# A change to a kernel

A Trainium2 kernel in raw Bass. Each change is traced through the code before it is run; then its result is given, and at the end why.

## The inputs

From the reference program:

~~~python
D_MODEL = 1024
BATCH = 1
SEQ = 512
DEPTH = 2
DEC_BATCH = 8
DEC_SEQ = 4
PAST_LEN = 1024
PAGE_SIZE = 128
N_META = 16
CHUNK = 128
M_HEADS = 4
M_DK = 128
M_DV = 128
F_HEADS = 8
F_DH = 64
R_HEADS = 4
R_DK = 128
R_DV = 128
ROPE_BASE = 10000.0
LRU_WIDTH = 512
LRU_BLOCKS = 8
LRU_BDIM = LRU_WIDTH // LRU_BLOCKS
LRU_C = 8.0
CONV_W = 4
D_FF = ((8 * D_MODEL // 3 + 255) // 256) * 256
EVEN_COLS = (M_HEADS * M_DK, M_HEADS * M_DK, M_HEADS * M_DV, M_HEADS * M_DV, M_HEADS, M_HEADS,
             F_HEADS * F_DH, F_HEADS * F_DH, F_HEADS * F_DH, F_HEADS)
ODD_COLS = (R_HEADS * R_DK, R_HEADS * R_DK, R_HEADS * R_DV, R_HEADS * R_DV, LRU_WIDTH, LRU_WIDTH)
MIX_EVEN = M_HEADS * M_DV + F_HEADS * F_DH
MIX_ODD = R_HEADS * R_DV + LRU_WIDTH
EPS = 1e-6
kernel_name = "hybrid_mlstm_fox_retnet_rglru_decode_step"
~~~

The reference program's inputs, by name, type and shape:

~~~text
x_prompt: float32 [1, 512, 1024]
x_sample: float32 [8, 4, 1024]
cache_fox_k: float32 [80, 128, 8, 64]
cache_fox_v: float32 [80, 128, 8, 64]
cache_fox_logf: float32 [80, 128, 8]
state_mlstm_C: float32 [8, 4, 128, 128]
state_mlstm_n: float32 [8, 4, 128]
state_mlstm_m: float32 [8, 4]
state_ret_S: float32 [8, 4, 128, 128]
state_lru_h: float32 [8, 512]
state_lru_conv: float32 [8, 3, 512]
page_table: int32 [8, 8]
meta_tokens: float32 [16, 1024]
w_in_even: float32 [1024, 3600]
b_mlstm_i: float32 [4]
b_mlstm_f: float32 [4]
b_fox_f: float32 [8]
w_out_even: float32 [1024, 1024]
w_in_odd: float32 [1024, 3072]
ret_ln_g: float32 [4, 128]
conv_w: float32 [4, 512]
conv_b: float32 [512]
lru_wa: float32 [8, 64, 64]
lru_ba: float32 [512]
lru_wx: float32 [8, 64, 64]
lru_bx: float32 [512]
lru_lambda: float32 [512]
w_out_odd: float32 [1024, 1024]
norm_g: float32 [2, 4, 1024]
ffn_wg: float32 [2, 1024, 2816]
ffn_wu: float32 [2, 1024, 2816]
ffn_wd: float32 [2, 2816, 1024]
~~~

## The kernel

This version passes the check below. Parts that the changes do not touch are left out, as marked.

~~~python
from contextlib import ExitStack
import numpy as np
import concourse.bass as bass
from concourse import mybir
F32 = mybir.dt.float32
F32R = mybir.dt.float32r
I32 = mybir.dt.int32
ALU = mybir.AluOpType
ACT = mybir.ActivationFunctionType
AX_X = mybir.AxisListType.X
D = 1024
KC = D // 128
# ... lines 13 to 22 left out
FC = FF // 128
# ... lines 24 to 31 left out
BLK = [(0, 128), (128, 128), (256, 128), (384, 128), (512, 16), (TP, NS)]
SB = 5
RANGES = [(0, 256), (256, T)]
# ... lines 35 to 79 left out
def hybrid_decoder(nc, io):
# ... lines 81 to 85 left out
    def stage_semaphores():
        used = []
        def new(name):
            sems[name] = sems.get(name, 0) + 1
            used.append(nc.alloc_semaphore(name=f"{name}_{sems[name]}"))
            return used[-1]
# ... lines 92 to 127 left out
    w_full = [sem("w_full_even"), sem("w_full_odd")]
# ... lines 129 to 158 left out
    def send(sp, unit, slot, u):
        for dst, src in unit(slot, u):
            sp.dma_start(dst, src).then_inc(w_full[slot], 16)
    def prefetch(sp, unit):
        for slot in range(2):
# ... lines 164 to 167 left out
        high, low = pieces
# ... lines 169 to 189 left out
    def project(unit, loads, iters, kc, x, dst, first, pieces, then=None, silu=None, beside=None, normed=False,
                scaled=False, split=False, following=None,
                pe_first=None, act_first=None, dve_first=None, act_last=None, dve_last=None, dve_after=None, bank_free=None):
        whole = kc == KC
        kp = kc if whole else kc // 2
        high, low = pieces
# ... lines 196 to 201 left out
        for slot in range(2):
# ... lines 203 to 210 left out
        next_high, next_low, _ = splitters(following[0], following[1], pieces, following[2]) if following else (None,) * 3
# ... lines 212 to 357 left out
        for _ in range(times):
# ... lines 359 to 407 left out
    def norm(o, post, pre, sq, dst=None, upcoming=None, beside=None, pool_work=None):
# ... lines 409 to 495 left out
    up = [gate_up_unit(io["ffn_wg"][l], io["ffn_wu"][l]) for l in range(2)]
    down = [down_unit(io["ffn_wd"][l]) for l in range(2)]
# ... lines 498 to 510 left out
        for r0, n, src in ((0, 64, io["norm_g"].rearrange("l n (k p) -> (l n k) p", p=128)),
                           (CONVW, 16, io["conv_w"].rearrange("j (k p) -> (j k) p", p=128)),
                           (CONVB, 4, io["conv_b"].rearrange("(k p) -> k p", p=128)),
                           (LBA, 4, io["lru_ba"].rearrange("(k p) -> k p", p=128)),
                           (LBX, 4, io["lru_bx"].rearrange("(k p) -> k p", p=128)),
                           (LLAM, 4, io["lru_lambda"].rearrange("(k p) -> k p", p=128)),
# ... lines 517 to 519 left out
        for dst, name in ((tri_ts, "tri_ts"), (tri_st, "tri_st"), (small, "small"), (smask, "smask")):
# ... lines 521 to 545 left out
    def page_numbers(b, engine=mybir.EngineType.SP):
        _, pages = nc.values_load_multi_w_load_instructions(
            page_ids[0:1, bass.ds(b * PAGES, PAGES)], engines=[engine], min_val=0, max_val=NPHYS - 1)
# ... lines 549 to 687 left out
        src = row[4][0:4, :]
# ... lines 689 to 723 left out
        at = ((b * 4 + hd // 2) * 3 + hd % 2) * FD
# ... lines 725 to 728 left out
        for dst, src in pairs:
# ... lines 730 to 805 left out
    S = [flat(mv)[:, 1200:2228], over_rows[:, 0:PAST + TS]]
# ... lines 807 to 818 left out
        _, pages = nc.values_load_multi_w_load_instructions(
            step_ids[0:1, bass.ds(4 * s, 4)], engines=[mybir.EngineType.SP], min_val=0, max_val=NPHYS - 1)
# ... lines 821 to 843 left out
        at = 128 * (s % 4)
# ... lines 845 to 1090 left out
        ebuf, _ = bufs
# ... lines 1092 to 1360 left out
        nc.scalar.activation(S[g], S[g], ACT.Exp, bias=st[:, 1:2], scale=1.0, accum_out=st[:, 2:3]).then_inc(s_x2, 1)
# ... lines 1362 to 1368 left out
    FR = [(0, 256), (256, TP)]
# ... lines 1370 to 1544 left out
    def close_layer(layer, units):
# ... lines 1546 to 1550 left out
        new, close_sems = stage_semaphores()
# ... lines 1552 to 1555 left out
        HF = (T - T0) // 2
        HALVES = [slice(T0, T0 + HF), slice(T0 + HF, T)]
        LIVE = slice(T0, T)
        def at(name, col, shape, dt=F32):
            names[name] = names.get(name, 0) + 1
            return nc.alloc_sbuf_tensor_at(f"{name}_{names[name]}", shape, dt, offset=base + 4 * col)
        if not last_layer:
# ... lines 1563 to 1581 left out
            TURNS = [(conv_in[:, c * 128:(c + 1) * 128], us[:, c, :, 0:3]) for c in range(4)] + [(h0_in[:, :], h0)]
# ... lines 1583 to 1591 left out
        hid_h = [at("hidden_high_a", 0, [128, FC, HF], F32R), at("hidden_high_b", 26912, [128, FC, HF], F32R)]
# ... lines 1593 to 1599 stand in the diff
        B11, B21 = block_at("b11", 1120, 0, 1120), block_at("b21", 3360, 2240, 3360)
# ... lines 1601 to 1607 stand in the diff
        S1, S2 = (ring[:, slot, 2048:2560] for slot in range(2))
        S3, S4 = at("w_sum_3", 40352, [128, 512]), at("w_sum_4", 13328, [128, 512])
        p1, p16, p7 = (at(n, 13840 + 280 * i, [128, HF]) for i, n in enumerate(("first_product", "products_1_6", "product_7")))
        GROUPS = [(0, 4), (4, 8), (8, 12), (12, 16), (16, 20), (20, 22)]
        w_h, w_l = at("w_high", 6160, [128, 2, 1408], F32R), at("w_low", 8976, [128, 2, 1408], F32R)
# ... lines 1613 to 1624 left out
# ... lines 1625 to 1631 stand in the diff
        hid_done = new("hidden")
        block_ready, block_by_pool, block_high, block_low = (new(n) for n in (
# ... lines 1634 to 1641 stand in the diff
             "first_half", "out_sum", "out_root", "post_normed", "residual", "x_high", "x_low", "h_squared",
             "h_squares_added", "h_sum", "h_root"))
        next_hi, next_lo, f_half, f_evac, f_sq, f_acc = (new(n) for n in (
# ... lines 1645 to 1648 left out
        W = sent[0]
# ... lines 1650 to 1653 left out
        def upto(i, slot, per, n, ahead=0):
# ... lines 1655 to 1661 stand in the diff
# ... lines 1662 to 1667 left out
        def up_raw(slot, p):
            return ring[:, slot, p * 1024:(p + 1) * 1024]
        def down_raw(slot, p):
            return ring[:, slot, p * 1408:(p + 1) * 1408]
        with nc.Block() as block:
            @block.sync
            def _(sp):
# ... lines 1675 to 1679 left out
                def when_split(count):
                    for p in range(2):
                        sp.wait_ge(w_lo[p], count)
                for u in (2, 3):
                    when_split(u - 1)
                    send(sp, units[0], u % 2, u)
# ... lines 1686 to 1704 stand in the diff
                    for b, (t0, n) in enumerate(BLK):
# ... lines 1706 to 1709 left out
# ... lines 1710 to 1716 stand in the diff
                    sp.wait_ge(next_lo, 2 * slot + 2)
                    send(sp, units[1], slot, UNITS[2 + slot])
                sp.wait_ge(used[1], DOWN_END + 2)
                sp.dma_start(rope, io["c_rope"]).then_inc(rope_full, 16)
# ... lines 1721 to 1727 stand in the diff
                        for a, name in enumerate(("lru_wa", "lru_wx")):
# ... lines 1729 to 1732 left out
# ... lines 1733 to 1739 stand in the diff
            @block.tensor
            def _(pe):
# ... lines 1742 to 1798 left out
                def first_tiles(nn, fh, fl, x, parts, ready, hsum):
# ... lines 1800 to 1818 left out
                    for k in range(KC):
# ... lines 1820 to 1829 stand in the diff
                    last.then_inc(used[p], 1)
                def product(i, slot, j):
# ... lines 1832 to 1839 left out
# ... lines 1840 to 1879 stand in the diff
                    wh, wl = chunks(w_h[:, p, :], 11), chunks(w_l[:, p, :], 11)
# ... lines 1881 to 1891 left out
# ... lines 1892 to 1912 stand in the diff
                        if k == 10:
                            last.then_inc(used[p], 1)
                first_down_tile()
                down_tile(0, 1)
                with pe.Fori(0, 2) as i:
                    for slot in range(2):
# ... lines 1919 to 1930 stand in the diff
                    mm(banks[1][:, 0:HF], ones[:, :], sq_o[:, HALVES[0]], start=False, stop=True).then_inc(o_sum, 1)
                down_piece(7, 1, 0, (1,), sum_first_half).then_inc(used[0], 1)
                down_piece(7, 1, 1, (1,)).then_inc(used[1], 1)
# ... lines 1934 to 1952 left out
                def turn(j):
# ... lines 1954 to 1960 left out
                    else:
                        n = dst.shape[0]
                        for c in range(4):
                            last = mm(bank[0:n, c * 128:(c + 1) * 128], src[c], ident[:, :], start=True, stop=True,
                                      is_transpose=True)
# ... lines 1966 to 1973 stand in the diff
                                    k == 0, k == KC - 1)
# ... lines 1975 to 1987 stand in the diff
            def _(act):
                def high(dst, src, p):
                    nc.scalar.copy(dst, src).then_inc(w_hi[p], 1)
# ... lines 1991 to 2053 left out
                def silu_of(i, slot):
                    act.wait_ge(tile_evac[2 * slot], i + 1)
                    nc.scalar.activation(silu[:, slot, LIVE], silu[:, slot, LIVE], ACT.Silu).then_inc(silu_act[slot], 1)
# ... lines 2057 to 2070 stand in the diff
                        act.wait_ge(sum_34, upto(i, slot, 2, 1))
                    if j == 6:
                        act.wait_ge(sum_34, upto(i, slot, 2, 2))
# ... lines 2074 to 2095 stand in the diff
                    return banks[3 * slot][:, 0:HF]
                def y_bank(slot):
                    return banks[3 * slot + 1][:, 0:HF]
                def product_1(i, slot):
                    act.wait_ge(pc_used, upto(i, slot, 7, 1))
                    nc.scalar.copy(p1[:, :], x_bank(slot)).then_inc(kept, 1)
                def products_1_6(i, slot):
                    act.wait_ge(pc_used, upto(i, slot, 7, 3))
                    if i is not None or slot:
                        act.wait_ge(added, upto(i, slot, 3, 3, -1))
                    nc.scalar.copy(p16[:, :], x_bank(slot)).then_inc(kept, 1)
                def product_7_and_gate(i, slot):
                    act.wait_ge(pc_used, upto(i, slot, 7, 4))
                    nc.scalar.copy(p7[:, :], y_bank(slot)).then_inc(kept, 1)
                    act.wait_ge(added, upto(i, slot, 3, 1))
                    half = silu[:, slot, HALVES[0]]
                    nc.scalar.activation(half, half, ACT.Silu).then_inc(gated, 1)
                def second_gate(i, slot):
                    act.wait_ge(pc_used, upto(i, slot, 7, 7))
                    nc.scalar.activation(silu[:, slot, HALVES[1]], x_bank(slot), ACT.Silu).then_inc(gated, 1)
# ... lines 2116 to 2122 left out
                def unit_by_scalar(i, slot):
                    product_1(i, slot)
                    next_piece(i, slot, 0)
                    next_piece(i, slot, 1)
                    products_1_6(i, slot)
                    next_piece(i, slot, 2)
                    product_7_and_gate(i, slot)
                    for j in (3, 4, 5):
                        next_piece(i, slot, j)
                    second_gate(i, slot)
                    next_piece(i, slot, 6)
# ... lines 2134 to 2142 left out
                    next_piece(None, 0, j)
# ... lines 2144 to 2153 stand in the diff
                    nc.scalar.copy(hid_h[e][:, c0:c1, :], hid[e][:, c0:c1, :]).then_inc(hid_high[e], 1)
# ... lines 2155 to 2189 stand in the diff
                    nc.scalar.activation(acc_o[:, LIVE] if first else sq_o[:, LIVE], o_, ACT.Square).then_inc(f_sq, 1)
# ... lines 2191 to 2199 stand in the diff
                        down_turn(i, slot)
# ... lines 2201 to 2226 left out
                def in_high(i, q):
                    p = q % 2
# ... lines 2229 to 2235 stand in the diff
                    if p == 0:
                        act.wait_ge(w_full[0], W_NEXT + 32)
                    act.wait_ge(used[p], DOWN_END)
                    high(chunks(w_h[:, p, 0:1024]), ring[:, 0, 0:2048].rearrange("p (k a n) -> p k a n", k=KC, a=2)[:, :, p], p)
                normalise(1, (layer + 1, 0), lambda a, k: n_b[:, k, 0] if a else n_h[:, k], lambda a, k: sq_n[k][:, :], in_first)
                for n in range(4, 24):
                    if n + 2 < 24:
# ... lines 2243 to 2249 stand in the diff
                        bank, dst = banks[4 + j % 4], TURNS[j][1]
                        if j < 4:
                            src = bank[:, 0:24].rearrange("p (b j) -> p b j", j=3)
                        else:
                            src = bank[:, 0:32] if j == 4 else bank[0:dst.shape[0], :]
                        nc.scalar.copy(dst, src).then_inc(turned_copied, 1)
            @block.vector
            def _(dve):
                v = nc.vector
                def low(dst, src, high_, p, count):
                    dve.wait_ge(w_hi[p], count)
                    v.tensor_tensor(dst, src, high_.bitcast(F32), ALU.subtract).then_inc(w_lo[p], 1)
# ... lines 2262 to 2322 left out
                def up_low(slot, p, count):
                    low(u_l[p][:, :], up_raw(slot, p), u_h[p][:, :], p, count)
                def up_evac(i, q):
                    slot, p = q // 2, q % 2
                    dve.wait_ge(used[p], i * 2 + (5 + slot))
# ... lines 2328 to 2334 stand in the diff
                                               banks[2 * q + a][:, 0:HF], ALU.mult)
                    last.then_inc(tile_evac[q], 1)
                def scaled(b, k0, a):
# ... lines 2338 to 2340 left out
                    last.then_inc(block_ready, 1)
# ... lines 2342 to 2353 stand in the diff
                    v.tensor_tensor(chunks(S1, 4), a21, a22, ALU.add).then_inc(sum_12, 1)
                    dve.wait_ge(sum_12, upto(i, slot, 2, 1))
                    v.tensor_tensor(chunks(S2, 4), chunks(S1, 4), a11, ALU.subtract).then_inc(sum_12, 1)
# ... lines 2357 to 2368 left out
                    v.reciprocal(rstd[:, HALVES[a]], rstd[:, HALVES[a]])
# ... lines 2370 to 2405 stand in the diff
                    dve.wait_ge(kept, upto(i, slot, 3, 3))
                    v.tensor_tensor(hid_at(hid[1], i, slot), p7[:, :], x_bank(slot), ALU.add).then_inc(added, 1)
                def first_up_sum(i, slot):
                    dve.wait_ge(pc_used, upto(i, slot, 7, 6))
                    v.tensor_tensor(hid_at(hid[0], i, slot), p16[:, :], banks[3 * slot + 1][:, 0:HF], ALU.add).then_inc(added, 1)
                def unit_by_vector(i, slot):
                    after = (i, 1) if slot == 0 else (0 if i is None else i + 1, 0)
                    w_sums(*after)
                    piece_low(*after, 0)
                    gate_sum(i, slot)
                    for j in (1, 2, 3):
                        piece_low(*after, j)
                    second_up_sum(i, slot)
                    piece_low(*after, 4)
                    first_up_sum(i, slot)
                    piece_low(*after, 5)
# ... lines 2422 to 2428 stand in the diff
                    piece_low(None, 1, j)
                second_up_sum(None, 0)
                piece_low(None, 1, 4)
                first_up_sum(None, 0)
# ... lines 2433 to 2472 stand in the diff
                            dve.wait_ge(f_acc, i * 2 + (slot - 1))
# ... lines 2474 to 2492 left out
                def in_low(slot, p, count):
                    low(chunks(w_l[:, p, 0:1024]), in_raw(slot, p), chunks(w_h[:, p, 0:1024]), p, count)
# ... lines 2495 to 2508 stand in the diff
# ... lines 2509 to 2538 left out
# ... lines 2539 to 2547 stand in the diff
# ... lines 2548 to 2552 left out
            def _(pool):
                g = nc.gpsimd
                def scaled_hidden(u):
                    i, slot = u // 2, u % 2
                    pool.wait_ge(tile_evac[2 * slot + 1], i + 1)
                    for a in range(2):
                        last = g.tensor_tensor(hid[a][:, u, :], silu[:, slot, HALVES[a]], rstd[:, HALVES[a]], ALU.mult)
                    last.then_inc(hid_done, 1)
                def block_to_low(b, n, count):
                    pool.wait_ge(block_high, n)
                    pool.wait_ge(block_ready, count)
                    g.tensor_tensor(b[2][:, :, :], b[0][:, :, :], b[1][:, :, :].bitcast(F32),
# ... lines 2565 to 2571 stand in the diff
# ... lines 2572 to 2576 left out
                def gated_hidden(i, slot):
                    pool.wait_ge(added, upto(i, slot, 3, 3))
                    pool.wait_ge(gated, upto(i, slot, 2, 2))
                    for a in range(2):
# ... lines 2581 to 2598 stand in the diff
                gated_hidden(None, 0)
                w_sum_4(0, 0)
# ... lines 2601 to 2620 stand in the diff
                        raw = ring[:, t // 2, 0:2048].rearrange("p (k a n) -> p k a n", k=KC, a=2)[:, :, t % 2]
                        g.tensor_tensor(chunks(g_l[:, t, :]), raw, chunks(g_h[:, t, :]).bitcast(F32),
# ... lines 2623 to 2630 stand in the diff
# ... lines 2631 to 2842 left out
    before = list(tr_n)
# ... lines 2844 to 2878 left out
~~~

## The check

Each version is built for the chip and then run in the instruction-level simulator with its race detector on. The run must end, and the outputs must be finite and agree with the reference within bounds. A version can fail by a data race, a semaphore race, a deadlock, NaN or inf, wrong values, a read of memory that it has not written, or a refusal by the build. The simulator fills memory that was never written with NaN and refuses most reads of bytes that still belong to an earlier tile. The race detector takes semaphore waits and drains, with what follows from them, as order. Queue order serves between TensorE's matmuls and transposes, except in the row-tile case below; on another engine it does not order a compute instruction's write after an earlier compute instruction's read, whatever the distance. It also counts as data races, when nothing orders them, two engines on one PSUM bank and 32-partition quadrant, reads included; two matmuls from different row tiles of one tiling mode into one bank and quadrant; and two Pool instructions in which different Q7 cores both read or both write the same 16 partitions, the cores being counted from each operand's start partition. A wait on an engine's compute instruction covers its earlier compute instructions. Most reads of SBUF or PSUM bytes last written under another tensor's name are refused, padding included.

## Change 1, to the kernel above

~~~diff
--- before.py
+++ after.py
@@ -1593,7 +1593,7 @@
         hid_l = [at("hidden_low_a", 20752, [128, FC, HF], F32R), at("hidden_low_b", 33072, [128, FC, HF], F32R)]
         hid = [at("hidden_a", 20752, [128, FC, HF]), at("hidden_b", 33072, [128, FC, HF])]
         u_h = [at("up_w_high", 9232 + 1024 * p, [128, 1024], F32R) for p in range(2)]
-        u_l = [at("up_w_low", 21872 + 1024 * p, [128, 1024], F32R) for p in range(2)]
+        u_l = [at("up_w_low", 22432 + 1024 * p, [128, 1024], F32R) for p in range(2)]
         def block_at(name, raw, high_, low_):
             return (at(name, raw, [128, 4, HF]), at(name + "_high", high_, [128, 4, HF], F32R),
                     at(name + "_low", low_, [128, 4, HF], F32R))
@@ -1601,7 +1601,7 @@
         T1, T2, T3 = (block_at("t1", 31392, 30272, 31392), block_at("t2", 26912, 4480, 26912),
                       block_at("t3", 29152, 28032, 29152))
         T4, B22 = block_at("t4", 37552, 16272, 17392), block_at("b22", 25040, 18512, 19632)
-        B12 = at("b12", 23920, [128, 4, HF])
+        B12 = at("b12", 36432, [128, 4, HF])
         RIGHT = (B11, B21, T2, T3, T1, T4, B22)
         pc_h = [at("piece_high", 6160 + 1024 * j, [128, 512], F32R) for j in range(7)]
         pc_l = [at("piece_low", 6672 + 1024 * j, [128, 512], F32R) for j in range(7)]
@@ -1625,7 +1625,7 @@
         sq_n = [at("next_squares", col, [128, HF]) for col in (*range(4096, 6056, HF), 24848)]
         acc_n = at("next_square_sum", 25128, [128, T])
         yt = at("tokens_out", 0, [128, 6, D])
-        UP_END, DOWN_END = 8, 16
+        UP_END, DOWN_END = 10, 18
         w_hi, w_lo, used = ([new(n) for _ in range(2)] for n in ("w_high", "w_low", "piece_used"))
         tile_evac = [new("tile_evacuated") for _ in range(4)]
         silu_act = [new("silu") for _ in range(2)]
@@ -1634,8 +1634,8 @@
             "x_block", "x_block_by_gpsimd", "x_block_high", "x_block_low"))
         sum_12, sum_34, pc_high, pc_low, pc_used, kept, added, gated = (new(n) for n in (
             "w_sums_1_2", "w_sums_3_4", "w_piece_high", "w_piece_low", "w_piece_used", "products_kept", "products_added", "gated"))
-        hid_high, hid_low_a, hid_low_b = ([new(n) for _ in range(k)] for n, k in (
-            ("hidden_high", 2), ("hidden_low_a", 1), ("hidden_low_b", 2)))
+        hid_high, hid_low = ([new(n) for _ in range(k)] for n, k in (
+            ("hidden_high", 2), ("hidden_low", 2)))
         (first_full, first_hi, first_lo, mix_h, mix_l, o_evac, o_evac_b, o_sq, o_acc, half_done, o_sum, o_root, y_done, h_done, xh_done, xl_done,
          h_sq, h_acc, h_sum, h_root) = (new(n) for n in (
              "first_w", "first_w_high", "first_w_low", "mix_high", "mix_low", "out_copied", "out_copied_by_scalar", "out_squared", "out_squares_added",
@@ -1655,7 +1655,7 @@
             m = slot + ahead
             return m * per + n if i is None else i * (2 * per) + ((2 + m) * per + n)
         def hid_at(t, i, slot):
-            c = 4 + slot
+            c = 6 + slot
             return t[:, c, :] if i is None else t[:, bass.ds(i * 2 + (2 + c), 1), :].rearrange("p a t -> p (a t)")
         def raw_of(slot):
             w = ring[:, slot, 0:2048].rearrange("p (a k n) -> p a k n", a=2, k=2)
@@ -1686,19 +1686,20 @@
                 for u in (2, 3):
                     when_split(u + 1)
                     send(sp, up[layer], u % 2, u)
-                for u in (4, 5):
+                for u in (4, 5, 6, 7):
                     when_split(u + 1)
                     send(sp, up[layer], u % 2, u)
-                with sp.Fori(0, 8) as i:
+                with sp.Fori(0, 7) as i:
                     for slot in range(2):
                         sp.wait_ge(pc_low, i * 14 + (7 * slot + 7))
-                        send(sp, up[layer], slot, i * 2 + (6 + slot))
-                sp.wait_ge(pc_low, 7 * 18)
-                for slot in range(2):
-                    send(sp, down[layer], slot, slot)
+                        send(sp, up[layer], slot, i * 2 + (8 + slot))
+                sp.wait_ge(pc_low, 7 * 15 + 5)
+                send(sp, down[layer], 0, 0)
+                sp.wait_ge(pc_low, 7 * 16)
+                send(sp, down[layer], 1, 1)
                 with sp.Fori(0, 3) as i:
                     for slot in range(2):
-                        when_split(i * 2 + (7 + slot))
+                        when_split(i * 2 + (9 + slot))
                         send(sp, down[layer], slot, i * 2 + (2 + slot))
                 if last_layer:
                     yp = io["y_prompt"][0]
@@ -1710,7 +1711,7 @@
                     sp.wait_ge(y_stored, 16 * len(BLK))
                     return
                 for slot in range(2):
-                    when_split(13 + slot)
+                    when_split(15 + slot)
                     send(sp, units[1], slot, UNITS[slot])
                     sp.dma_start(decays[slot], io["c_decay"][:, slot, :]).then_inc(decay_in, 16)
                 for slot in range(2):
@@ -1721,7 +1722,7 @@
                 sp.dma_start(conv_in, io["state_lru_conv"].rearrange("b j n -> (b j) n")).then_inc(lru_in, 16)
                 sp.dma_start(h0_in[:, :], io["state_lru_h"].rearrange("b (k p) -> (b k) p", p=128)).then_inc(lru_in, 16)
                 for s in range(4, 12):
-                    when_split(11 + s)
+                    when_split(13 + s)
                     send(sp, units[1], s % 2, UNITS[s])
                     if s == 5:
                         sp.wait_ge(lru_zero, 1)
@@ -1733,7 +1734,7 @@
                 for i in range(2):
                     sp.dma_start(decays[2 + i], io["c_decay"][:, 2 + i, :]).then_inc(decay_in, 16)
                 for slot in range(2):
-                    when_split(23 + slot)
+                    when_split(25 + slot)
                     send(sp, units[2], slot, slot)
                 sp.wait_ge(lru_w, 16 * 4)
                 sp.wait_ge(decay_in, 16 * 4)
@@ -1820,10 +1821,10 @@
                         first_products(nn, fw, x, k, 1, (3,))
                 first_tiles(0, f_h, f_l, lambda a, k: (x_h[:, k, HALVES[a]], x_l[:, k, HALVES[a]]), (acc, sq[6], sq[7]),
                             (o_sq, 16), acc_h)
-                for q in range(4):
-                    p = q % 2
-                    pe.wait_ge(w_lo[p], 5 + q // 2)
-                    pe.wait_ge(tile_evac[q], 1)
+                for n in range(8):
+                    q, p = n % 4, n % 2
+                    pe.wait_ge(w_lo[p], 5 + n // 2)
+                    pe.wait_ge(tile_evac[q], 1 + n // 4)
                     wh, wl = chunks(u_h[p][:, :]), chunks(u_l[p][:, :])
                     for k in range(KC):
                         last = both(q, wh[:, k], wl[:, k], x_of(x_h, k), x_of(x_l, k), k == 0, k == KC - 1)
@@ -1840,40 +1841,40 @@
                     last.then_inc(pc_used, 1)
                 def seven_products(i, slot):
                     first = i is None
+                    def right_block(count):
+                        if first and slot == 0:
+                            pe.wait_ge(block_low, count)
                     if first and slot == 0:
-                        pe.wait_ge(tile_evac[0], 2)
-                        pe.wait_ge(tile_evac[1], 2)
-                        pe.wait_ge(block_by_pool, 2)
+                        pe.wait_ge(tile_evac[0], 3)
+                        pe.wait_ge(tile_evac[1], 3)
                     elif first:
-                        pe.wait_ge(tile_evac[2], 2)
+                        pe.wait_ge(tile_evac[2], 3)
                     else:
                         pe.wait_ge(gated, upto(i, slot, 2, 2, -2))
+                    right_block(1)
                     product(i, slot, 0)
-                    if first and slot == 0:
-                        pe.wait_ge(block_by_pool, 3)
+                    right_block(2)
                     product(i, slot, 1)
                     pe.wait_ge(kept, upto(i, slot, 3, 1))
-                    if first and slot == 0:
-                        pe.wait_ge(block_low, 2)
+                    right_block(3)
                     product(i, slot, 2)
                     if not first:
                         pe.wait_ge(added, upto(i, slot, 3, 3, -2))
-                    elif slot == 0:
-                        pe.wait_ge(block_by_pool, 4)
+                    right_block(4)
                     product(i, slot, 3)
                     pe.wait_ge(kept, upto(i, slot, 3, 2))
+                    right_block(5)
                     product(i, slot, 4)
                     pe.wait_ge(kept, upto(i, slot, 3, 3))
                     if first and slot == 0:
-                        pe.wait_ge(block_low, 3)
+                        pe.wait_ge(block_by_pool, 1)
                     product(i, slot, 5)
                     pe.wait_ge(added, upto(i, slot, 3, 2))
-                    if first and slot == 0:
-                        pe.wait_ge(block_low, 4)
+                    right_block(6)
                     product(i, slot, 6)
                 for slot in range(2):
                     seven_products(None, slot)
-                with pe.Fori(0, 8) as i:
+                with pe.Fori(0, 7) as i:
                     for slot in range(2):
                         seven_products(i, slot)
                 def down_piece(m, slot, p, halves, between=None):
@@ -1892,21 +1893,21 @@
                     return last
                 def down_tile(i, slot):
                     for p in range(2):
-                        pe.wait_ge(w_lo[p], i * 2 + (7 + slot))
+                        pe.wait_ge(w_lo[p], i * 2 + (9 + slot))
                         if p == 0:
-                            pe.wait_ge(tile_evac[2 * slot], i + 2)
+                            pe.wait_ge(tile_evac[2 * slot], i + 3)
                         down_piece(i, slot, p, (0, 1)).then_inc(used[p], 1)
                 def first_down_tile():
-                    pe.wait_ge(added, 3 * 18)
-                    pe.wait_ge(gated, 2 * 18)
+                    pe.wait_ge(added, 3 * 15)
+                    pe.wait_ge(gated, 2 * 15)
                     for kk in range(FC):
                         p, k = kk // 11, kk % 11
                         if k == 0:
-                            pe.wait_ge(w_lo[p], 7)
+                            pe.wait_ge(w_lo[p], 9)
                         for n, (c0, _) in enumerate(GROUPS):
                             if c0 == kk:
-                                pe.wait_ge(hid_low_a[0], n + 1)
-                                pe.wait_ge(hid_low_b[n // 3], n % 3 + 1)
+                                for e in range(2):
+                                    pe.wait_ge(hid_low[e], n + 1)
                         wh, wl = chunks(w_h[:, p, :], 11), chunks(w_l[:, p, :], 11)
                         last = both(0, wh[:, k], wl[:, k], [t[:, kk, :] for t in hid_h], [t[:, kk, :] for t in hid_l],
                                     kk == 0, kk == FC - 1)
@@ -1919,12 +1920,12 @@
                         down_tile(i + 1, slot)
                 down_tile(3, 0)
                 for p in range(2):
-                    pe.wait_ge(w_lo[p], 14)
-                pe.wait_ge(tile_evac[2], 5)
+                    pe.wait_ge(w_lo[p], 16)
+                pe.wait_ge(tile_evac[2], 6)
                 down_piece(7, 1, 0, (0,))
                 down_piece(7, 1, 1, (0,)).then_inc(f_half, 1)
                 def sum_first_half():
-                    pe.wait_ge(tile_evac[0], 6)
+                    pe.wait_ge(tile_evac[0], 7)
                     pe.wait_ge(f_acc, 6)
                     mm(banks[1][:, 0:HF], ones[:, :], acc_o[:, HALVES[0]], start=True, stop=False)
                     pe.wait_ge(f_sq, 8)
@@ -1966,8 +1967,8 @@
                     last.then_inc(turned, 1)
                 for n in range(4, 24):
                     p, t = n % 2, in_tile(n)
-                    pe.wait_ge(w_lo[p], 13 + n // 2)
-                    pe.wait_ge(tile_evac[t], (6, 2, 5, 2)[t] + (1 if n < 8 else 2 + (n - 8) // 2))
+                    pe.wait_ge(w_lo[p], 15 + n // 2)
+                    pe.wait_ge(tile_evac[t], (7, 3, 6, 3)[t] + (1 if n < 8 else 2 + (n - 8) // 2))
                     wh, wl = piece(p)
                     for k in range(KC):
                         last = both(t, wh[:, k], wl[:, k], [n_h[:, k], n_b[:, k, 0]], [n_l[:, k], n_b[:, k, 1]],
@@ -1975,13 +1976,13 @@
                     last.then_inc(used[p], 1)
                     if n == 10:
                         pe.wait_ge(lru_in, 32)
-                        pe.wait_ge(tile_evac[2], 7)
-                        pe.wait_ge(tile_evac[3], 4)
+                        pe.wait_ge(tile_evac[2], 8)
+                        pe.wait_ge(tile_evac[3], 5)
                     if n == 14:
                         pe.wait_ge(rotated, 8)
                     if n == 17:
-                        pe.wait_ge(tile_evac[0], 6 + 2 + 4)
-                        pe.wait_ge(tile_evac[1], 2 + 2 + 4)
+                        pe.wait_ge(tile_evac[0], 7 + 2 + 4)
+                        pe.wait_ge(tile_evac[1], 3 + 2 + 4)
                     for j in TURNS_AT.get(n, ()):
                         turn(j)
             @block.scalar
@@ -2057,14 +2058,14 @@
                 def block_to_high(b, n, ready, count):
                     act.wait_ge(ready, count)
                     nc.scalar.copy(b[1][:, :, :], b[0][:, :, :]).then_inc(block_high, 1)
-                def third_up_high(p):
+                def later_up_high(u, p):
                     if p == 0:
-                        act.wait_ge(w_full[1], W + 32 + 32)
-                    act.wait_ge(used[p], 7)
-                    high(u_h[p][:, :], up_raw(1, p), p)
+                        act.wait_ge(w_full[u % 2], W + 32 + 32 * (u // 2))
+                    act.wait_ge(used[p], u + 4)
+                    high(u_h[p][:, :], up_raw(u % 2, p), p)
                 def piece_high(i, slot, j):
                     if j == 0:
-                        act.wait_ge(w_full[slot], W + 32 + 64 if i is None else i * 32 + (W + 32 + 96))
+                        act.wait_ge(w_full[slot], W + 32 + 96 if i is None else i * 32 + (W + 32 + 128))
                     if j == 2:
                         act.wait_ge(sum_12, upto(i, slot, 2, 2))
                     if j == 3:
@@ -2074,22 +2075,28 @@
                     src = piece_src(slot, j)
                     dst = chunks(pc_h[j][:, :], 4) if j in (0, 1, 5) else pc_h[j][:, :]
                     nc.scalar.copy(dst, chunks(src, 4) if j in (0, 1, 5) else src).then_inc(pc_high, 1)
-                for slot in range(2):
-                    silu_of(0, slot)
+                silu_of(0, 0)
                 block_to_high(B11, 1, block_ready, 1)
+                silu_of(0, 1)
+                later_up_high(3, 0)
                 block_to_high(T1, 2, block_ready, 3)
-                third_up_high(0)
+                silu_of(1, 0)
+                later_up_high(3, 1)
                 block_to_high(B21, 3, block_ready, 4)
-                silu_of(1, 0)
                 block_to_high(T2, 4, block_ready, 6)
-                block_to_high(T3, 5, block_by_pool, 1)
-                third_up_high(1)
+                later_up_high(4, 0)
+                block_to_high(T3, 5, block_ready, 8)
+                silu_of(1, 1)
+                later_up_high(4, 1)
+                later_up_high(5, 0)
+                silu_of(2, 0)
+                later_up_high(5, 1)
                 for j in range(3):
                     piece_high(None, 0, j)
-                silu_of(1, 1)
-                act.wait_ge(used[0], 8)
+                silu_of(2, 1)
+                act.wait_ge(used[0], 10)
                 piece_high(None, 0, 3)
-                act.wait_ge(used[1], 8)
+                act.wait_ge(used[1], 10)
                 piece_high(None, 0, 4)
                 block_to_high(T4, 6, block_ready, 7)
                 def x_bank(slot):
@@ -2144,10 +2151,10 @@
                 second_gate(None, 0)
                 next_piece(None, 0, 6)
                 unit_by_scalar(None, 1)
-                with act.Fori(0, 7) as i:
+                with act.Fori(0, 6) as i:
                     for slot in range(2):
                         unit_by_scalar(i, slot)
-                unit_by_scalar(7, 0)
+                unit_by_scalar(6, 0)
                 def hidden_high(n, e):
                     c0, c1 = GROUPS[n]
                     act.wait_ge(hid_done, c1)
@@ -2155,35 +2162,31 @@
                 def down_high(p):
                     if p == 0:
                         act.wait_ge(w_full[0], W + 32 + 320 + 16)
-                    act.wait_ge(pc_used, 7 * 17 + 5 + p)
+                    act.wait_ge(pc_used, 7 * 15 + 2 + p)
                     high(w_h[:, p, :], down_raw(0, p), p)
-                product_1(7, 1)
-                act.wait_ge(pc_used, 7 * 17 + 2)
+                product_1(6, 1)
                 hidden_high(0, 0)
                 hidden_high(1, 0)
-                products_1_6(7, 1)
+                down_high(0)
+                products_1_6(6, 1)
+                hidden_high(0, 1)
+                product_7_and_gate(6, 1)
+                hidden_high(1, 1)
                 hidden_high(2, 0)
-                hidden_high(0, 1)
-                product_7_and_gate(7, 1)
-                hidden_high(3, 0)
-                hidden_high(1, 1)
-                down_high(0)
-                hidden_high(4, 0)
-                hidden_high(2, 1)
                 down_high(1)
-                second_gate(7, 1)
-                hidden_high(3, 1)
-                hidden_high(4, 1)
-                hidden_high(5, 0)
-                hidden_high(5, 1)
+                second_gate(6, 1)
+                for n in (2, 3, 4, 5):
+                    if n > 2:
+                        hidden_high(n, 0)
+                    hidden_high(n, 1)
                 nc.scalar.activation(eps[:, 1:2], eps[:, 0:1], ACT.Sqrt)
                 def down_turn(i, slot, first=False):
                     for p in range(2):
                         if p == 0:
                             act.wait_ge(w_full[1 - slot], i * 16 + (W + 32 + 320 + 16 + 16 * slot))
-                        act.wait_ge(used[p], i * 2 + (9 + slot))
+                        act.wait_ge(used[p], i * 2 + (11 + slot))
                         high(w_h[:, p, :], down_raw(1 - slot, p), p)
-                    act.wait_ge(tile_evac[2 * slot], i + 3)
+                    act.wait_ge(tile_evac[2 * slot], i + 4)
                     if not first:
                         act.wait_ge(f_acc, i * 2 + (slot - 1))
                     o_ = out[:, bass.ds(i * 2 + slot, 1), LIVE].rearrange("p a t -> p (a t)")
@@ -2191,9 +2194,9 @@
                 down_turn(0, 0, True)
                 act.wait_ge(w_full[0], W + 32 + 320 + 32)
                 for p in range(2):
-                    act.wait_ge(used[p], 10)
+                    act.wait_ge(used[p], 12)
                     high(w_h[:, p, :], down_raw(0, p), p)
-                act.wait_ge(tile_evac[2], 3)
+                act.wait_ge(tile_evac[2], 4)
                 nc.scalar.activation(sq_o[:, LIVE], out[:, 1, LIVE], ACT.Square).then_inc(f_sq, 1)
                 with act.Fori(1, 3) as i:
                     for slot in range(2):
@@ -2229,7 +2232,7 @@
                     slot = 1 - q // 2
                     if p == 0:
                         act.wait_ge(w_full[slot], i * 16 + (W_NEXT + 16 + 16 * (q // 2)))
-                    act.wait_ge(used[p], i * 2 + (17 + q // 2))
+                    act.wait_ge(used[p], i * 2 + (19 + q // 2))
                     raw = ring[:, slot, 0:2048].rearrange("p (k a n) -> p k a n", k=KC, a=2)[:, :, p]
                     high(chunks(w_h[:, p, 0:1024]), raw, p)
                 def in_first(p):
@@ -2243,7 +2246,7 @@
                         in_high(n // 4, n % 4)
                     if 6 <= n < 10:
                         c = n - 6
-                        act.wait_ge(tile_evac[c], (6, 2, 5, 2)[c] + 2)
+                        act.wait_ge(tile_evac[c], (7, 3, 6, 3)[c] + 2)
                         nc.scalar.mul(Pt[:, 4 + c, :], Pt[:, 4 + c, :], QK_SCALE).then_inc(rk_scaled, 1)
                     for j in TURNS_AT.get(n, ()):
                         act.wait_ge(turned, j + 1)
@@ -2328,7 +2331,7 @@
                     if p:
                         dve.wait_ge(silu_act[slot], i + 1)
                     elif i:
-                        dve.wait_ge(hid_done, slot + 1)
+                        dve.wait_ge(hid_done, 2 * (i - 1) + slot + 1)
                     for a in range(2):
                         c = HALVES[a]
                         last = v.tensor_tensor(silu[:, slot, c], silu[:, slot, c] if p else rstd[:, c],
@@ -2342,12 +2345,13 @@
                 def difference(out_, x, y, count):
                     dve.wait_ge(block_ready, count)
                     v.tensor_tensor(out_[:, :, :], x[:, :, :], y[:, :, :], ALU.subtract).then_inc(block_ready, 1)
-                def block_to_low(b, n):
+                def block_to_low(b, n, count):
                     dve.wait_ge(block_high, n)
+                    dve.wait_ge(block_ready, count)
                     v.tensor_tensor(b[2][:, :, :], b[0][:, :, :], b[1][:, :, :].bitcast(F32), ALU.subtract).then_inc(block_low, 1)
                 def w_sums(i, slot):
                     a11, a12, a21, a22 = raw_of(slot)
-                    dve.wait_ge(w_full[slot], W + 32 + 64 if i is None else i * 32 + (W + 32 + 96))
+                    dve.wait_ge(w_full[slot], W + 32 + 96 if i is None else i * 32 + (W + 32 + 128))
                     if i is not None or slot:
                         dve.wait_ge(sum_34, upto(i, slot, 2, 2, -1))
                         dve.wait_ge(pc_low, upto(i, slot, 7, 5, -1))
@@ -2370,36 +2374,47 @@
                 v.drain()
                 up_evac(0, 0)
                 up_low(0, 1, 5)
+                up_evac(0, 2)
+                up_evac(0, 1)
                 scaled(B11[0], 0, 0)
-                up_evac(0, 1)
+                up_evac(0, 3)
                 scaled(B12, 0, 1)
-                up_evac(0, 2)
-                up_evac(0, 3)
+                up_low(1, 0, 6)
                 difference(T1[0], B12, B11[0], 2)
+                up_evac(1, 0)
                 scaled(B21[0], 4, 0)
+                up_low(1, 1, 6)
+                up_evac(1, 1)
                 scaled(B22[0], 4, 1)
                 difference(T2[0], B22[0], T1[0], 5)
                 difference(T4[0], B21[0], T2[0], 6)
-                up_low(1, 0, 6)
-                up_evac(1, 0)
-                block_to_low(T1, 2)
-                block_to_low(T2, 4)
-                up_low(1, 1, 6)
-                up_evac(1, 1)
+                up_low(0, 0, 7)
+                difference(T3[0], B22[0], B12, 5)
+                up_evac(1, 2)
+                block_to_low(B11, 1, 3)
+                up_low(0, 1, 7)
+                up_evac(1, 3)
+                block_to_low(B21, 3, 7)
+                block_to_low(T2, 4, 8)
+                up_low(1, 0, 8)
+                up_evac(2, 0)
+                block_to_low(T3, 5, 8)
+                up_low(1, 1, 8)
+                up_evac(2, 1)
+                block_to_low(T1, 2, 6)
                 w_sums(None, 0)
                 for j in range(3):
                     piece_low(None, 0, j)
-                up_evac(1, 2)
+                up_evac(2, 2)
                 piece_low(None, 0, 3)
-                up_evac(1, 3)
+                up_evac(2, 3)
                 piece_low(None, 0, 4)
-                block_to_low(T4, 6)
                 def x_bank(slot):
                     return banks[3 * slot][:, 0:HF]
                 def gate_sum(i, slot):
                     dve.wait_ge(pc_used, upto(i, slot, 7, 2))
                     dve.wait_ge(kept, upto(i, slot, 3, 1))
-                    dve.wait_ge(hid_done, upto(i, slot, 1, 3))
+                    dve.wait_ge(hid_done, upto(i, slot, 1, 5))
                     v.tensor_tensor(silu[:, slot, HALVES[0]], p1[:, :], banks[3 * slot + 2][:, 0:HF], ALU.add).then_inc(added, 1)
                 def second_up_sum(i, slot):
                     dve.wait_ge(pc_used, upto(i, slot, 7, 5))
@@ -2422,7 +2437,7 @@
                     piece_low(*after, 6)
                 piece_low(None, 0, 5)
                 gate_sum(None, 0)
-                block_to_low(B22, 7)
+                block_to_low(B22, 7, 5)
                 piece_low(None, 0, 6)
                 w_sums(None, 1)
                 for j in (0, 1, 2, 3):
@@ -2433,40 +2448,41 @@
                 piece_low(None, 1, 5)
                 piece_low(None, 1, 6)
                 unit_by_vector(None, 1)
-                with dve.Fori(0, 7) as i:
+                with dve.Fori(0, 6) as i:
                     for slot in range(2):
                         unit_by_vector(i, slot)
-                unit_by_vector(7, 0)
+                unit_by_vector(6, 0)
                 def hidden_low(n, e):
                     c0, c1 = GROUPS[n]
                     dve.wait_ge(hid_high[e], n + 1)
                     v.tensor_tensor(hid_l[e][:, c0:c1, :], hid[e][:, c0:c1, :], hid_h[e][:, c0:c1, :].bitcast(F32),
-                                    ALU.subtract).then_inc(hid_low_b[1] if e else hid_low_a[0], 1)
+                                    ALU.subtract).then_inc(hid_low[e], 1)
                 def down_low(p):
-                    low(w_l[:, p, :], down_raw(0, p), w_h[:, p, :], p, 7)
-                gate_sum(7, 1)
-                for n in range(3):
-                    hidden_low(n, 0)
-                second_up_sum(7, 1)
-                hidden_low(3, 0)
-                first_up_sum(7, 1)
+                    low(w_l[:, p, :], down_raw(0, p), w_h[:, p, :], p, 9)
+                gate_sum(6, 1)
+                hidden_low(0, 0)
+                hidden_low(1, 0)
+                hidden_low(0, 1)
+                second_up_sum(6, 1)
                 down_low(0)
-                hidden_low(4, 0)
+                first_up_sum(6, 1)
+                hidden_low(1, 1)
+                hidden_low(2, 0)
+                hidden_low(2, 1)
                 down_low(1)
-                hidden_low(3, 1)
-                hidden_low(4, 1)
-                hidden_low(5, 0)
-                hidden_low(5, 1)
+                for n in (3, 4, 5):
+                    for e in range(2):
+                        hidden_low(n, e)
                 def down_turn(i, slot, first=False, more=True):
                     for p in range(2):
                         if p:
-                            dve.wait_ge(used[1], i * 2 + (9 + slot))
+                            dve.wait_ge(used[1], i * 2 + (11 + slot))
                             for a in range(2):
                                 o_ = out[:, bass.ds(i * 2 + slot, 1), HALVES[a]].rearrange("p a t -> p (a t)")
                                 last = v.tensor_copy(o_, banks[4 * slot + a][:, 0:HF])
                             last.then_inc(tile_evac[2 * slot], 1)
                         if more:
-                            low(w_l[:, p, :], down_raw(1 - slot, p), w_h[:, p, :], p, i * 2 + (8 + slot))
+                            low(w_l[:, p, :], down_raw(1 - slot, p), w_h[:, p, :], p, i * 2 + (10 + slot))
                     if not first:
                         dve.wait_ge(f_sq, i * 2 + (slot + 1))
                         if not (isinstance(i, int) and i == 0):
@@ -2495,14 +2511,14 @@
                 normalise(1, out, (layer, 3), (layer + 1, 0),
                           lambda a, k: (n_b[:, k, 0], n_b[:, k, 1]) if a else (n_h[:, k], n_l[:, k]),
                           lambda a, k: sq_n[k][:, :], acc_n)
-                in_low(0, 0, 15)
+                in_low(0, 0, 17)
                 for a in range(2):
                     dve.wait_ge(h_root, 2 + a + 1)
                     v.reciprocal(rstd[:, HALVES[a]], rstd[:, HALVES[a]])
                 v.drain()
                 def in_evac(n):
                     t, at_ = in_tile(n), chunk_of(n)
-                    dve.wait_ge(used[n % 2], 17 + n // 2)
+                    dve.wait_ge(used[n % 2], 19 + n // 2)
                     for a in range(2):
                         last = v.tensor_tensor(Pt[:, at_, HALVES[a]], banks[2 * t + a][:, 0:HF], rstd[:, HALVES[a]], ALU.mult)
                     last.then_inc(tile_evac[t], 1)
@@ -2539,9 +2555,9 @@
                 for n in range(24):
                     in_evac(n)
                     if n == 0:
-                        in_low(0, 1, 15)
+                        in_low(0, 1, 17)
                     if 4 <= n < 22:
-                        in_low((n // 2 + 1) % 2, n % 2, 14 + n // 2)
+                        in_low((n // 2 + 1) % 2, n % 2, 16 + n // 2)
                     if 5 <= n < 13:
                         rotate(n - 5)
                     if n == 13:
@@ -2565,7 +2581,7 @@
                                     ALU.subtract).then_inc(block_by_pool, 1)
                 def w_sum_3(i, slot):
                     a11, a12, a21, a22 = raw_of(slot)
-                    pool.wait_ge(w_full[slot], W + 32 + 64 if i is None else i * 32 + (W + 32 + 96))
+                    pool.wait_ge(w_full[slot], W + 32 + 96 if i is None else i * 32 + (W + 32 + 128))
                     if i is not None or slot:
                         pool.wait_ge(pc_low, upto(i, slot, 7, 4, -1))
                     g.tensor_tensor(chunks(S3[:, :], 4), a11, a21, ALU.subtract).then_inc(sum_34, 1)
@@ -2581,18 +2597,14 @@
                         x = hid_at(hid[a], i, slot)
                         last = g.tensor_tensor(x, x, silu[:, slot, HALVES[a]], ALU.mult)
                     last.then_inc(hid_done, 1)
-                scaled_hidden(0)
-                scaled_hidden(1)
-                pool.wait_ge(block_ready, 5)
-                g.tensor_tensor(T3[0][:, :, :], B22[0][:, :, :], B12[:, :, :], ALU.subtract).then_inc(block_by_pool, 1)
-                block_to_low(B11, 1, 3)
-                scaled_hidden(2)
-                block_to_low(B21, 3, 7)
+                for u in range(4):
+                    scaled_hidden(u)
                 w_sum_3(None, 0)
-                block_to_low(T3, 5, 7)
-                pool.wait_ge(used[1], 8)
+                scaled_hidden(4)
+                pool.wait_ge(used[1], 10)
                 w_sum_4(None, 0)
-                scaled_hidden(3)
+                block_to_low(T4, 6, 8)
+                scaled_hidden(5)
                 w_sum_3(None, 1)
                 w_sum_4(None, 1)
                 w_sum_3(0, 0)
@@ -2601,20 +2613,13 @@
                 w_sum_3(0, 1)
                 gated_hidden(None, 1)
                 w_sum_4(0, 1)
-                with pool.Fori(0, 7) as i:
+                with pool.Fori(0, 6) as i:
                     for slot in range(2):
                         w_sum_3(i + 1, slot)
                         gated_hidden(i, slot)
                         w_sum_4(i + 1, slot)
-                gated_hidden(7, 0)
-                def hidden_low(n):
-                    c0, c1 = GROUPS[n]
-                    pool.wait_ge(hid_high[1], n + 1)
-                    g.tensor_tensor(hid_l[1][:, c0:c1, :], hid[1][:, c0:c1, :], hid_h[1][:, c0:c1, :].bitcast(F32),
-                                    ALU.subtract).then_inc(hid_low_b[0], 1)
-                for n in range(3):
-                    hidden_low(n)
-                gated_hidden(7, 1)
+                gated_hidden(6, 0)
+                gated_hidden(6, 1)
                 if not last_layer:
                     for t in range(4):
                         pool.wait_ge(next_hi, t + 1)
@@ -2623,8 +2628,8 @@
                                         ALU.subtract).then_inc(next_lo, 1)
                     pool.wait_ge(used[1], DOWN_END + 2)
                     g.memset(wab, 0.0).then_inc(lru_zero, 1)
-                    pool.wait_ge(tile_evac[0], 6 + 2 + 2)
-                    pool.wait_ge(tile_evac[1], 2 + 2 + 2)
+                    pool.wait_ge(tile_evac[0], 7 + 2 + 2)
+                    pool.wait_ge(tile_evac[1], 3 + 2 + 2)
                     for c in range(4):
                         g.tensor_copy(us[:, c, :, 3:7],
                                       Pt[:, 16 + c, TP:T].rearrange("p (b t) -> p b t", t=TS)).then_inc(us_new, 1)
~~~

### Trace

1. Hunks in order.
- Addresses: `u_l` to 22432, `B12` to 36432.
- Constants: `UP_END, DOWN_END = 10, 18`. `hid_low_a/b` become `hid_low[2]`. `hid_at` uses `c = 6 + slot`.
- SP: up units 6, 7 join the direct list, the loop is 7 trips, and down slot 0 is sent at `pc_low` 110.
- PE: eight plain tiles, new `block_low` counts, 7 trips, new first down waits.
- ACT: `later_up_high`, a reordered prologue, 6 trips, a reordered tail.
- DVE: T3 and most lows arrive here, with new `hid_done` waits.
- Pool: its only block work is now T4 low.
- Next-layer counts of `used` and `w_lo` grow by 2, those of `tile_evac` by 1.

2. Unit count. Plain units are now 0..5. Strassen units are 6, 7 and then 2·7 = 14 more, 8..21, so 22 = FC. `hid_at` at i=0 slot 0 gives 2+6 = 8, and at i=6 slot 1 gives 12+9 = 21. SP's loop sends `i*2 + (8 + slot)`, 8..21. DVE, ACT and Pool each run (None,·), six trips, then (6,0) and (6,1). The counts agree.

3. Addresses, with HF = 280 columns from the 1120 spacing. `hid[0]` chunks 0..5 fill 20752..22432. `u_l` now fills 22432..24480, and B22 raw begins at 25040. The old `u_l` would have met chunk 4 at 21872; the new one does not. `B12` fills 36432..37552, ending where T4 raw begins, and is chunk 12..15 of `hid[1]`, written only from unit 12. Do earlier readers still hold the new bytes? `scaled(B12, 0, 1)` follows `up_evac(0, 3)`, which waits `used[1]` at 6, so both first units are finished. For columns 23920..24480 the first-weight addresses are left out, so that cannot be closed from the print, nor is a fault shown.

4. Plain tile counts. `up_evac` waits `used[p]` at `i*2 + (5 + slot)`: units 0..5 are 5..10. PE's n=0 waits `w_lo` 5 and `tile_evac` 1; n=7 waits 8 and 2. `later_up_high(u)` waits `used` u+4, exactly unit u-1, whose `u_h` it overwrites. DMA counts: u=3 W+64, u=4 W+96, u=5 W+96, unit 6 W+128, unit 8 W+160, as sent. SP's `when_split(u + 1)` frees the slot of unit u-2 for u = 4 to 7.

5. Can the new prologue deadlock?
- DVE evacuates q0 and q2. ACT does `silu_of(0,0)`, B11 high after block_ready 1, `silu_of(0,1)`, which feeds `up_evac(0,3)`.
- `up_low(1,0,6)` needs ACT's (3,0), needing `used[0]` 7, needing `w_lo[0]` 5 and `tile_evac[0]` 1: present.
- `up_low(1,1,6)` needs T1 high (ready 3), `silu_of(1,0)` and `used[1]` 7: present.
- `up_low(0,0,7)` needs B21 high (4), T2 high (6) and `used[0]` 8; T2 and T4 are issued before it.
- `up_low(0,1,7)` needs T3 high at block_ready 8; `difference(T3...)` precedes it.
- `up_low(1,0,8)` needs `used[0]` 9: `w_lo[0]` 7 and `tile_evac[0]` 2 exist.
- `up_low(1,1,8)` needs `silu_of(2,0)`, after `up_evac(2,0)`.
- `up_evac(2,2)` waits `hid_done` 4, which Pool's four `scaled_hidden` give. Its silu comes after pieces 0..2, whose sums DVE has issued. Piece 3 then finds `used[0]` 10 and `sum_34` 1.
No cycle appears.

6. Block hazards. block_ready: B11 1, B12 2, T1 3, B21 4, B22 5, T2 6, T4 7, T3 8. Lows written in place over raws need the raw's readers finished: B11 waits 3 (T1), B21 waits 7 (T4), T2 waits 8 (T4), T1 waits 6 (T2). T3 waits 8. block_low runs B11, B21, T2, T3, T1, B22. RIGHT is (B11, B21, T2, T3, T1, T4, B22), so `right_block(1..5)`, block_by_pool 1 and `right_block(6)` each name the right block. T4 low on Pool waits block_high 6, and ACT makes T4 high after piece 4; Pool needs nothing later.

7. silu reuse. `up_evac(2,slot)` waits `hid_done` 3 or 4, the scaled unit two earlier. `gate_sum` waits `upto(i, slot, 1, 5)`: unit 6 waits 5, unit 7 waits 6, unit 21 waits 20. Each is the previous user of that silu slot.

8. Early down send. SP waits `pc_low` 7·15+5 = 110 and writes 2816 columns of slot 0, S1 at 2048 included. Pieces 0, 1, 5 are the four-chunk raw forms, 2 waits the sum pair, 3 and 6 wait `sum_34`; that leaves S1 for piece 4, the fifth. 110 covers it. The formula of `w_sum_4` and `piece_src` are left out; `w_sums` itself rewrites S1 after the same fifth piece. Slot 0's raw reads ended at 105.

9. ACT tail. `product_1(6,1)` waits pc_used 106: B11 is free, which is hidden_high a groups 0 and 1 (0..2240). `down_high(0)` waits 107 and overwrites 6160..7568, pieces 0 and 1. `down_high(1)` waits 108, pieces 1 and 2. `hidden_high(0,1)` writes T2 low's columns after `products_1_6` saw 108. `hidden_high(1,1)` writes T3 high's after 109. a group 2 is B21 high, free since 107. The rest follow 112.

10. DVE tail. `down_low(0)` writes 8976..10384, pieces 2..4, after `second_up_sum` saw 110. `down_low(1)` writes 10384..11792, pieces 4 and 5, after 111. `hidden_low(0,1)` before `second_up_sum` needs ACT past `products_1_6`: pc_used 108 and added 45, both available. No cycle.

11. First down tile waits added 45 and gated 30, though totals are 48 and 32. Is bank use safe? It writes banks 0 and 1; unit 21 sits in banks 3..5, and 45/30 cover unit 20's readers. `down_tile(0,1)` writes banks 4 and 5 with `tile_evac[2]` at 3, already true. But the first tile's last groups wait `hid_low[e]` 6, which needs hid_done 22, where Pool waited added 48 and gated 32. That orders bank 4's last DVE read before bank 4's matmul.

12. Later counts. Down: w_lo 9..16, used 11..18. tile_evac[0] runs 3+4 = 7 and the sum waits 7; tile_evac[2] waits 6 before the split tile. Next layer begins at w_lo 17 and used 19, with offsets (7,3,6,3). `in_low` at n=4 gives 18, and PE's n=6 waits 18. These are consistent.

13. Weighing. The riskiest new access is `down_tile(0,1)` into banks 4 and 5, closed by `pe.wait_ge(hid_low[e], n + 1)` through Pool's `added` and `gated` waits. The unprinted tenants of 23920..24480 remain the residual doubt. The forecast is that this version passes.

Verdict before the run: it passes the check (chance of passing: 79 in 100).

### Result

The version passed the check. It also gave the right result on a Trainium2 chip.

## Why change 1 passed

A near version failed with a data race:

~~~text
RaceCondition: Single-core race (core 0)
WRITE(ring_1) without proper synchronization with prior op WRITE(ring_1) which is DVE instruction #854, but this WRITE is only synchronized with DVE instructions through #853. The current op is SDMA packets on HWDGE queue of SP (qSPDynamicHW) engines 0,1,2,3,4,5,6,7,8,9,10,11,12,13,14,15 (#265 on engine 0).
Prior Instruction I-11673 : DVE TensorTensor wait:S[w_piece_low_1]>=103 out=[dt.float32@ring_1_set+2048:[[5632, 128], [1, 512]]] in=[dt.float32@ring_1_set+3840:[[5632, 128], [1, 512]], dt.float32@ring_1_set+4352:[[5632, 128], [1, 512]]] op=AluOpType.add  update:S[w_sums_1_2_1]++1
[cut]
~~~

From that version to this one:

~~~diff
--- before.py
+++ after.py
@@ -1694,9 +1694,6 @@
                         sp.wait_ge(pc_low, i * 14 + (7 * slot + 7))
                         send(sp, up[layer], slot, i * 2 + (8 + slot))
-                sp.wait_ge(pc_low, 7 * 15)
-                for n, (dst, src) in enumerate(down[layer](0, 0)):
-                    if n:
-                        sp.wait_ge(pc_low, 7 * 15 + 5)
-                    sp.dma_start(dst, src).then_inc(w_full[0], 16)
+                sp.wait_ge(pc_low, 7 * 15 + 5)
+                send(sp, down[layer], 0, 0)
                 sp.wait_ge(pc_low, 7 * 16)
                 send(sp, down[layer], 1, 1)
~~~

The place that could most easily break is the early send of down unit 0. `S1, S2 = (ring[:, slot, 2048:2560] for slot in range(2))` puts S1 in ring slot 0 for every unit, odd ones included. `w_sums(6, 1)` therefore reads its raw pieces from slot 1 but writes its first sum into slot 0.

The near version's run shows it. Its message names a DVE add with `wait:S[w_piece_low_1]>=103`, inputs at ring+3840 and +4352 (slot 1's third and fourth 512 columns, slot 1 starting at 2816) and output at ring+2048. That is S1 of the last Strassen unit. The near version issued its first down DMA after `7 * 15` = 105, the count at the end of the previous unit's seventh piece. In `unit_by_vector(6, 0)` the new sums come after that piece, hence order only through DVE #853 and not #854. The message gives only the queue, but the DMA can only be the one with n = 0: in the near version any later down DMA waits for 110 or more, which covers #854.

This version waits `7 * 15 + 5` = 110 before it sends any of down unit 0. DVE reaches 110 after writing S1 and lowering the fifth piece. The rule, from the check and the message, is that a wait on an engine's compute instruction covers its earlier compute instructions, not later ones. The pass in the simulator and the right result on the chip were both observed.

The trace in hindsight. Step 8 decided it: it saw that the send overwrites S1 and that 110, not the raw readers' 105, is the needed count. It did not spell out that the last odd unit's S1 lies in slot 0. Step 8 rested partly on the left-out `piece_src` and `w_sum_4`, and step 3 left columns 23920 to 24480 open because their other tenants are not printed; the pass settles both for the check. Steps 9 to 11 recount: `down_high` waits 107 and 108, the final totals are 48 and 32, and `hid_low[e]` 6 holds back `down_tile(0, 1)`.

To carry over. When a DMA refill of a ring slot is moved earlier, list the scratch views inside that slot as well as its raw data, and check that the wait covers their last writer and reader, including work for the other slot's unit.
